# A change to a kernel

A Trainium2 kernel in Tile. Each change is traced through the code before it is run; then its result is given, and at the end why.

## The inputs

From the reference program:

~~~python
D_MODEL = 1024
BATCH = 1
SEQ = 512
DEPTH = 1
D_MIX = D_MODEL
N_MIXERS = 4
GROUP_W = D_MIX // N_MIXERS
HEAD_DIM = 64
N_HEADS_G = GROUP_W // HEAD_DIM
SSD_STATE = 128
SSD_CONV = 4
SSD_CHUNK = 128
RWKV_DECAY_LORA = 32
RWKV_A_LORA = 32
RWKV_GATE_LORA = 64
RWKV_GN_EPS = 64e-5
GLA_DK = GROUP_W // 2
GLA_HEAD_K = GLA_DK // N_HEADS_G
GLA_GATE_LORA = 16
GLA_GATE_TAU = 16.0
GLA_CHUNK = 64
MLSTM_CONV = 4
MLSTM_CHUNK = 64
N_EXPERTS = 32
TOP_K = 4
D_EXPERT = D_MODEL
SWIGLU_LIMIT = 7.0
SWIGLU_ALPHA = 1.702
EXPERT_BLOCK = 128
PLE_DIM = 256
DEEPNORM_ALPHA = (2 * DEPTH) ** 0.25
DEEPNORM_BETA = (8 * DEPTH) ** -0.25
LN_EPS = 1e-5
NORM_EPS = 1e-5
SSD_SPLITS = (GROUP_W, GROUP_W, SSD_STATE, SSD_STATE, N_HEADS_G)
RWKV_SPLITS = (GROUP_W, GROUP_W, GROUP_W, RWKV_DECAY_LORA, RWKV_A_LORA, RWKV_GATE_LORA)
GLA_SPLITS = (GLA_DK, GLA_DK, GROUP_W, GLA_GATE_LORA, GROUP_W)
MLSTM_SPLITS = (GROUP_W, GROUP_W, GROUP_W, N_HEADS_G, N_HEADS_G, GROUP_W)
~~~

The reference program's inputs, by name, type and shape:

~~~text
x: float32 [1, 512, 1024]
p: float32 [1, 1, 512, 256]
w_in: float32 [1, 1024, 3484]
w_out: float32 [1, 1024, 1024]
ln1_g: float32 [1, 1024]
ln1_b: float32 [1, 1024]
ssd_conv_w: float32 [1, 4, 512]
ssd_conv_b: float32 [1, 512]
ssd_a_log: float32 [1, 4]
ssd_dt_bias: float32 [1, 4]
ssd_d: float32 [1, 4]
ssd_norm_g: float32 [1, 256]
rwkv_mu: float32 [1, 896]
rwkv_w0: float32 [1, 256]
rwkv_w_up: float32 [1, 32, 256]
rwkv_a0: float32 [1, 256]
rwkv_a_up: float32 [1, 32, 256]
rwkv_g_up: float32 [1, 64, 256]
rwkv_k_k: float32 [1, 256]
rwkv_k_a: float32 [1, 256]
rwkv_r_k: float32 [1, 4, 64]
rwkv_ln_g: float32 [1, 256]
rwkv_ln_b: float32 [1, 256]
gla_gate_up: float32 [1, 16, 128]
gla_gate_b: float32 [1, 128]
gla_norm_g: float32 [1, 256]
mlstm_conv_w: float32 [1, 4, 512]
mlstm_conv_b: float32 [1, 512]
mlstm_i_b: float32 [1, 4]
mlstm_f_b: float32 [1, 4]
mlstm_norm_g: float32 [1, 256]
router_w: float32 [1, 1024, 32]
router_b: float32 [1, 32]
exp_w_gu: float32 [1, 32, 1024, 2048]
exp_b_gu: float32 [1, 32, 2048]
exp_w_down: float32 [1, 32, 1024, 1024]
exp_b_down: float32 [1, 32, 1024]
ple_gate_w: float32 [1, 1024, 1024]
ple_proj: float32 [1, 256, 1024]
ln2_g: float32 [1, 1024]
ln2_b: float32 [1, 1024]
~~~

## The kernel

This version passes the check below. Parts that the changes do not touch are left out, as marked.

~~~python
import math
from contextlib import ExitStack
import concourse.bass as bass
import concourse.tile as tile
from concourse import mybir
from concourse._compat import with_exitstack
F32 = mybir.dt.float32
F32R = mybir.dt.float32r
BF = mybir.dt.bfloat16
I32 = mybir.dt.int32
U32 = mybir.dt.uint32
AF = mybir.ActivationFunctionType
ALU = mybir.AluOpType
PSUM = bass.MemoryType.PSUM
DRAM = bass.MemoryType.DRAM
ALPHA = 2.0 ** 0.25
T = 512
D = 1024
E = 32
NT = 4
KT = 8
C0 = math.exp(-0.5)
SLOTS = {"rb": 14, "xh": 8, "wr": 2, "wh": 2, "wl": 2, "zb": 4, "zc": 7, "yy": 2, "rc": 4, "rd": 6, "mc": 5, "md": 4}
BANKS = {"r": 2, "o": 1, "p": 2, "m": 3}
RING2 = 8
RING3, XG, AB = 8, 2, 2
CAP = 96
NS = CAP // 32
OPT = {"conv": ("sx0",), "lnt": ("vv","va","aa","va"), "lov": ("zb",), "pl": (0,5,8,13,16,21), "pt": (), "em": 20, "wk": 6, "ml": 0, "hold": 0, "gm": (0,), "pe": 0, "order": "SABZDIgvLqmoM", "wm": (10,8,0), "bn": (), "ad": (), "rb": (2,0,3), "pf": {(0,1):15}, "ex": 4, "xq": 1, "aq": 1,  "ap": 2, "t1": (8,8), "pa": 1,  "op": ((2,1),(0,))}
EMPTY = 4096.0
BLOCKS = ["lora", "rk0", "rk1", "rr0", "rr1", "rv0", "rv1", "small", "sx0", "sx1", "sB", "sC",
          "mq0", "mq1", "mk0", "mk1", "gq", "gk"]
BI = {n: i for i, n in enumerate(BLOCKS)}
GROUPS = ["sz", "go", "mv", "gv", "mo"]
GI = {n: i for i, n in enumerate(GROUPS)}
PV = {}
def _pv(name, n):
    PV[name] = (sum(w for _, w in PV.values()), n)
# ... lines 39 to 41 left out
NPV = sum(w for _, w in PV.values())
@with_exitstack
def tile_hybrid_trunk(ctx: ExitStack, tc: tile.TileContext, A, out, dbg=None):
    nc = tc.nc
    v, s, g, pe, sy = nc.vector, nc.scalar, nc.gpsimd, nc.tensor, nc.sync
    const = ctx.enter_context(tc.tile_pool(name="const", bufs=1))
    dram = ctx.enter_context(tc.tile_pool(name="dram", bufs=1, space=DRAM))
    ident = const.tile([128, 128], F32, name="ident")
# ... lines 50 to 52 left out
    ones = const.tile([128, 128], F32, name="ones")
    v.memset(ones, 1.0)
    tri = const.tile([128, 128], F32, name="tri")
    g.affine_select(out=tri, in_=ones, compare_op=ALU.is_ge, fill=0.0, base=0,
                    pattern=[[1, 128]], channel_multiplier=-1)
    x1d = dram.tile([T, D], F32, name="x1d")
    accd = dram.tile([T, D], F32, name="accd")
    ovt = dram.tile([128, E + 2], F32, name="ovt")
    ove = dram.tile([128, 1], I32, name="ove")
    R = {
        "rankm": const.tile([128, NT, E], F32, name="rankm"),
        "aux": const.tile([128, NT, E, 5], BF, name="aux"),
        "cnt": const.tile([128, E], F32, name="cnt"),
        "biasd": dram.tile([96, 3 * D], BF, name="biasd"),
        "sel": const.tile([96, E], BF, name="sel"),
        "iota": const.tile([128, 128], BF, name="iota"), "iota3": const.tile([128, NS, 4, 32], BF, name="iota3"),
        "row": const.tile([128, 1], F32, name="row"), "auxi": const.tile([128, NT, 2], BF, name="auxi"), "mx": const.tile([128, NT, 8], F32, name="mx"), "oh": const.tile([128, NT, 4, E], BF, name="oh"),
    }
    rbp = ctx.enter_context(tc.tile_pool(name="rbp", bufs=1, side="right"))
# ... lines 72 to 76 left out
def _rsqrt(nc, pool, y, x, scale, eps, name):
    v = nc.vector
    z, a = pool.tile(y.shape, F32, name=name + "z"), pool.tile(y.shape, F32, name=name + "a")
# ... lines 80 to 84 left out
        for _ in range(3):
# ... lines 86 to 91 left out
    for _ in range(3):
# ... lines 93 to 95 left out
def mixers(tc, nc, A, rbp, dram, mix, ctx, ident, ones, tri, x1d, accd, R, dbg):
    v, s, g, pe, sy = nc.vector, nc.scalar, nc.gpsimd, nc.tensor, nc.sync
    mp = mix.enter_context(tc.tile_pool(name="mp", bufs=1))
    wk = mix.enter_context(tc.tile_pool(name="wk", bufs=1))
    wq = mix.enter_context(tc.tile_pool(name="wq", bufs=1))
    early = ExitStack()
    wrp = ctx.enter_context(tc.tile_pool(name="wrp", bufs=1, side="right"))
    wz = early.enter_context(tc.tile_pool(name="wz", bufs=1, side="right"))
    pg = mix.enter_context(tc.tile_pool(name="pg", bufs=1, space=PSUM))
    def tl(tag, shape, name, dtype=F32):
        return {"rb": rbp, "zb": wz, "zc": wz, "rd": wz, "wr": wrp, "yy": wq, "rc": wq, "mc": wq}.get(tag, wk).tile(shape, dtype, name=name, tag=tag, bufs=SLOTS[tag])
    def ps(tag, name):
        return pg.tile([128, 512], F32, name=name, tag=tag, bufs=BANKS[tag])
    def mm(o, l, r, start=True, stop=True, **kw):
        pe.matmul(o, l, r, start=start, stop=stop, **kw)
    def flat(t):
        return t.rearrange("p a b -> p (a b)")
    W2 = [128, 2, 512]
    def split(src, shape, name, hi="wh", lo="wl", raw="wr"):
        w = tl(raw, shape, name)
        sy.dma_start(w, src)
        wh, wl = tl(hi, shape, name + "h", F32R), tl(lo, shape, name + "l", F32R)
        s.activation(wh, w, AF.Copy)
        (v if (raw if raw == "zb" else name[:2]) in OPT["lov"] else g).tensor_sub(wl, w, wh.bitcast(F32))
        return wh, wl
    def wsplit(i):
        return split(A["wA"][i], [128, KT, 128], "w")
    def warm(n):
        p = ps("m", "warm")
        for _ in range(n):
            mm(p, wt[:, 0:128], wt)
    wt = mp.tile([128, 512], BF, name="wt")
# ... lines 128 to 132 left out
    pv = mp.tile([128, NPV], F32, name="pv")
    tv = mp.tile([128, 16], F32, name="tv")
    up = mp.tile([128, 256], F32, name="up")
    gup = mp.tile([128, 128], F32, name="gup")
    gv = mp.tile([128, 4, 256], F32, name="gv")
# ... lines 138 to 141 left out
    def P(name, i=0, t=pv):
        o, n = PV[name]
        assert i < n
        return t[:, o + i:o + i + 1]
    omu = mp.tile([128, 7], F32, name="omu")
    v.tensor_scalar(omu, pv[:, 0:7], -1.0, 1.0, op0=ALU.mult, op1=ALU.add)
    pvh = mp.tile([128, NPV], F32, name="pvh")
    v.tensor_scalar(pvh, pv, 0.5, None, op0=ALU.mult)
    H = lambda name, i=0: P(name, i, pvh)
    kb = mp.tile([128, 2], F32, name="kb")
# ... lines 152 to 160 left out
    m64 = mp.tile([128, 2, 64], F32, name="m64")
# ... lines 162 to 167 left out
    mbd = mp.tile([128, 128], F32, name="mbd")
    g.tensor_copy(mbd, tri)
    g.memset(mbd[0:64, 64:128], 0.0)
    idb, neg = mp.tile([128, 128], BF, name="idb"), mp.tile([128, 128], BF, name="neg")
    v.tensor_copy(idb, ident)
    v.tensor_scalar(neg, tri, -1.0, 1e9, op0=ALU.add, op1=ALU.mult)
    def masked4(p):
        mm(p, idb, neg[:, None].to_broadcast([128, 4, 128]), start=False, stop=True, skip_group_check=True)
    def proj(name):
        i = BI[name]
        wh, wl = w0 if i == 0 else wsplit(i)
        p = ps("p", "pj")
        n = 0
        for a, b in ((wh, xh), (wl, xh), (wh, xl)):
            for k in range(KT):
                if i == 0 and n in (2, 4, 6):
                    warm(OPT["wm"][1])
                mm(p, a[:, k], b[k // 2][:, k % 2], start=(n == 0), stop=(n == 3 * KT - 1))
                n += 1
        return p
    def projt(name):
        i = GI[name]
        w = [split(A["wT"][i, h], [128, 4, 256], "w") for h in range(2)]
        for c in range(NT):
            tk = slice(128 * c, 128 * c + 128)
            p = ps("p", "pt")
            n = 0
            for a, b in ((0, xh), (1, xh), (0, xl)):
                for k in range(KT):
                    mm(p[:, 0:256], b[k // 2][:, k % 2, tk], w[k // 4][a][:, k % 4], start=(n == 0), stop=(n == 3 * KT - 1))
                    n += 1
            yield p[:, 0:256]
    Y = {}
    def finish_tm(name, k, i, y, tag, pt="m"):
        if k // 2 not in Y:
            Y[k // 2] = (tl(tag, W2, name + "h", F32R), tl(tag, W2, name + "l", F32R))
# ... lines 204 to 211 left out
        if dbg is not None and name in dbg:
            sy.dma_start(dbg[name][128 * i:128 * i + 128], y)
    def rsqrt(y, x, scale, eps, name):
        _rsqrt(nc, mp, y, x, scale, eps, name)
    def shift_mix(p, i, dst):
        s.activation(dst, p, AF.Copy, scale=omu[:, i:i + 1])
        v.scalar_tensor_tensor(dst[:, 1:], p[:, :511], P("mu", i), dst[:, 1:], op0=ALU.mult, op1=ALU.add)
    HP = [(j, p, slice(64 * p, 64 * p + 64)) for j in range(2) for p in range(2)]
    def rwkv():
        lo = tl("rc", [128, 512], "lo")
# ... lines 222 to 247 left out
        ep, em, eex = tl("rb", W2, "ep"), tl("rb", W2, "em"), sgw
        s.activation(ep, cs, AF.Exp, scale=-C0 / 2)
        s.activation(em, cs, AF.Exp, scale=C0 / 2)
# ... lines 251 to 265 left out
        AR = [tl("rb", [128, 8, 2, 64], f"AR{j}") for j in range(2)]
        KB = [tl("rb", [128, 8, 2, 64], f"KB{j}") for j in range(2)]
# ... lines 268 to 272 left out
        pend = mp.tile([128, 2, 8, 1], F32, name="pend")
# ... lines 274 to 277 left out
        G = [tl("rb", [128, 2, 4, 2, 64], f"G{i}") for i in range(NT)]
        gd = dram.tile([2, NT, 2, 4, 32, 32], F32, name="gd")
# ... lines 280 to 319 left out
        td = [dram.tile([2, 2, 32, 512], F32, name=f"td{n}") for n in range(2)]
        for t_, src in zip(td, (Tx, Tn)):
            sy.dma_start(t_.rearrange("q d b n -> (q d b) n"), flat(src))
        AQ = tl("rb", [128, 32, 32], "AQ")
# ... lines 324 to 343 left out
        SS = mp.tile([128, 2, 2, 2, 64], F32, name="SS", tag="SS")
        g.memset(SS, 0.0)
        SP = mp.tile([128, 2, 64], F32, name="SP")
        def turned(c):
            tk = slice(64 * c, 64 * c + 64)
            KT_, VU = tl("rd", [128, 256], "KT"), tl("rd", [128, 4, 64], "VU")
            p_ = ps("o", "kT")
            for j in range(2):
                pe.transpose(p_[:, 128 * j:128 * j + 128], KB[j][:, c].rearrange("p a b -> p (a b)"), ident)
                pe.transpose(p_[0:64, 256 + 128 * j:384 + 128 * j], rv_[:, j, tk], ident)
            s.activation(KT_, p_[:, 0:256], AF.Copy)
            s.activation(VU[0:64].rearrange("p a b -> p (a b)"), p_[0:64, 256:512], AF.Copy)
            return KT_, VU
        ahead = turned(0)
        for c in range(8):
            i, cc = c // 2, c % 2
            S0, S1 = SS[:, c % 2], SS[:, (c + 1) % 2]
            KT_, VU = ahead
            if c < 7:
                ahead = turned(c + 1)
            W = tl("rd", [128, 4, 64], "W")
# ... lines 365 to 397 left out
            mu = mp.tile([128, 3, 4], F32, name=f"rmu{i}")
# ... lines 399 to 437 left out
    Z = {}
    q8 = lambda n: mp.tile([128, NT, 8], F32, name=n)
    q4 = lambda n: mp.tile([128, NT, 4], F32, name=n)
    def bc4(ap):
        return ap[:, None].to_broadcast([128, NT, 4])
    def group(name, fn, tag="zb"):
        t_ = Z[name] = tl(tag, [128, NT, 256], "z_" + name)
        for i, p in enumerate(projt(name)):
            if fn == "value":
                s.activation(t_[:, i], p, AF.Copy)
            else:
                s.activation(t_[:, i], p, AF.Tanh, scale=0.5)
            if fn == "silu":
                v.scalar_tensor_tensor(t_[:, i], t_[:, i], 1.0, p, op0=ALU.add, op1=ALU.mult)
    def small():
# ... lines 453 to 491 left out
        Z["la"], Z["ge"], Z["eq"] = la, ge, eq
    def wide(src, name, tag="mc"):
        t = tl(tag, [128, NT, 4, 32], name)
        g.memset(t, 0.0)
        v.tensor_copy(t[:, :, :, 0], src)
        return t.rearrange("p i h c -> p i (h c)")
    def rows_of(src, name, pt, tag):
        w = wide(src, name + "w", tag)
        p = ps(pt, name)
        for c in range(NT):
            pe.transpose(p[:, 128 * c:128 * c + 128], w[:, c], ident)
        return p
    def cols_of(rows, name, pt):
        p = ps(pt, name)
        for c in range(NT):
            pe.transpose(p[:, 128 * c:128 * c + 128], rows[:, 128 * c:128 * c + 128], ident)
        return p.rearrange("p (i h c) -> p i h c", i=NT, h=4)[:, :, :, 0]
    h64_ = lambda t: t.rearrange("p (h d) -> p h d", d=64)
    def ssd():
        sp = Z["sp"]
        xs, Bf, Cf = Z["xs"], Z["Bf"], Z["Cf"]
        sA, adt = mp.tile([128, 4], F32, name="sA"), q4("adt")
# ... lines 514 to 518 left out
        ac = mp.tile([128, 2, NT, 4], F32, name="ac")
# ... lines 520 to 526 left out
        prev = mp.tile([128, 2, 4, 64], F32, name="prev")
        for c in range(NT):
# ... lines 529 to 572 left out
            sq, sr = tl("md", [128, 256], "sq"), mp.tile([128, 2], F32, name=f"srs{c}")
# ... lines 574 to 577 left out
    def mlstm():
# ... lines 579 to 589 left out
        for i in reversed(range(NT)):
# ... lines 591 to 622 left out
            rd = mp.tile([128, 5, 4], F32, name=f"rd{i}")
# ... lines 624 to 640 left out
    def gla():
# ... lines 642 to 663 left out
        for c in range(7):
            i, cp = c // 2, c % 2
            r = slice(64 * cp, 64 * cp + 64)
            for h in range(4):
                mm(pc[cp][32 * h:32 * h + 32, 64 * i:64 * i + 64], kdt[r, i, 32 * h:32 * h + 32],
# ... lines 669 to 673 left out
        for c in range(NT):
            tk = slice(128 * c, 128 * c + 128)
            p = ps("m", "ga")
            for i in range(2):
# ... lines 678 to 685 left out
            for cp in range(2):
                if c == 0 and cp == 0:
                    continue
                t64 = slice(128 * c + 64 * cp, 128 * c + 64 * cp + 64)
                for h in range(4):
                    mm(po[64 * cp:64 * cp + 64, 64 * h:64 * h + 64], qb[h // 2][:, h % 2, t64], gs[:, 2 * c + cp],
# ... lines 692 to 695 left out
            gr = mp.tile([128, 2, 4], F32, name=f"grs{c}")
# ... lines 697 to 702 left out
    def biases():
        it = tl("md", [128, 128], "it", I32)
        g.iota(it, pattern=[[1, 128]], base=1, channel_multiplier=0)
        v.tensor_copy(R["iota"], it)
        for c in range(4):
            v.tensor_copy(R["iota3"][:, :, c], R["iota"][:, 0:CAP].rearrange("p (s t) -> p s t", t=32))
        v.tensor_scalar(i32f, it[:, 0:E], -1.0, None, op0=ALU.add)
        g.iota(it[:, 0:1], pattern=[[1, 1]], base=0, channel_multiplier=1)
        v.tensor_copy(R["row"], it[:, 0:1])
        v.tensor_copy(trib, tri)
# ... lines 713 to 718 left out
        for c in range(6):
            cc = slice(512 * c, 512 * c + 512)
            b0, bb = tl("mc", [96, 512], "b0"), tl("md", [96, 512], "bb", BF)
            for q in range(3):
                sy.dma_start(b0[32 * q:32 * q + 32], A["bias"][:, cc])
            s.activation(bb, b0, AF.Copy)
            for n in (64, 32):
                g.tensor_sub(b0[0:n], b0[0:n], bb[0:n])
                s.activation(bb[0:n], b0[0:n], AF.Copy)
            sy.dma_start(R["biasd"][:, cc], bb)
    late = dbg is None or "x1" in dbg or "acc" in dbg
    xt, L = [], {}
    def residual():
# ... lines 732 to 737 left out
        L["rb"] = mp.tile([128, E], F32, name="rb")
        sy.dma_start(L["rb"], A["rb"].to_broadcast([128, E]))
        lnT = mp.tile([128, 2, KT], F32, name="lnT")
        sy.dma_start(lnT, A["lnT"])
# ... lines 742 to 748 left out
        L["rs"] = mp.tile([128, E], F32, name="rsum")
        v.tensor_add(L["rb"], L["rb"], p[:, 0:E])
        s.activation(L["rs"], p[:, E:2 * E], AF.Copy)
        for i in range(NT):
            xt.append(tl("xh", [128, D], f"xt{i}"))
            sy.dma_start(xt[i], A["xt"][:, i])
            s.activation(xt[i], xt[i], AF.Copy, scale=ALPHA)
    def mixed(p, i, kq, w, first, last):
        tk = slice(128 * i, 128 * i + 128)
        for kk in range(2):
            for y, u in ((0, 0), (1, 0), (0, 1)):
                mm(p, Y[kq][y][:, kk, tk], w[u][:, kk], start=(first and kk + y + u == 0), stop=(last and kk + u == 2))
    def added(p, i, h, total=None):
        hs = slice(512 * h, 512 * h + 512)
        if total is None:
            v.tensor_add(xt[i][:, hs], xt[i][:, hs], p)
        else:
            v.scalar_tensor_tensor(xt[i][:, hs], p, 1.0, xt[i][:, hs], op0=ALU.mult, op1=ALU.add, accum_out=total)
    def wout(h, kq, *tags):
        return split(A["wO"][h, kq], [128, 2, 512], "wo", *tags)
    seq = ["rb"] * 7 + ["r2"] * RING2 + ["rb"] * (SLOTS["rb"] - 9) + ["wr"] * 2 + ["r3"] * RING3 + ["rb"] * 2
    room = {**SLOTS, "r2": RING2, "r3": RING3, "pp": NT}
    def raw(look=False):
        n = R["n"]
        if n < len(seq) + OPT["ex"]:
            tag = (seq[:-2] + ["pp"] * OPT["ex"] + seq[-2:])[n]
        else:
            tag = seq[(n - OPT["ex"]) % len(seq)]
        if look:
            return tag, R["at"].get(tag, 0) % room[tag]
        R["n"] += 1
        R["at"][tag] = R["at"].get(tag, 0) + 1
        return R["pools"][tag].tile([128, D], F32, name="w", tag=tag, bufs=room[tag])
    def ahead(n):
        for _ in range(n):
            R["taken"].append(raw(look=True))
            w = raw()
            sy.dma_start(w, A["we"][0, len(R["pre"])])
            R["pre"].append(w)
    R["pre"], R["raw"], R["n"], R["at"], R["taken"] = [], raw, 0, {}, []
    R["peek"] = lambda: raw(look=True)
    def outproj():
        for h in range(2):
            banks = {}
            for n, kqs in enumerate(((2, 1), (0,))):
                w = [wout(h, kq) for kq in kqs]
                ahead(OPT["pf"].get((n, h), 0))
                for i in reversed(range(NT)):
                    if n == 0:
                        banks[i] = ps("pr"[i % 2], "mix")
                    for kq, u in zip(kqs, w):
                        mixed(banks[i], i, kq, u, kq == 2, kq == 0 and not (h == 1 and OPT["hold"]))
                    if n == 1 and not (h == 1 and OPT["hold"]):
                        added(banks[i], i, h)
        return banks
    mx = R["mx"]
    mi = mp.tile([128, NT, 8], U32, name="mi")
    st = mp.tile([128, NT, 2], F32, name="st")
    ag = mp.tile([128, NT, 2], F32, name="ag")
    rs = mp.tile([128, NT, 2], F32, name="rs")
    mskb = mp.tile([128, NT, E], BF, name="mskb")
    i32f = mp.tile([128, E], F32, name="i32f")
    trib, onb = mp.tile([128, 128], BF, name="trib"), mp.tile([128, 128], BF, name="onb")
    def norm1(i):
        for h in range(2):
            if h == 1 and OPT["hold"]:
                p = banks[i]
                mixed(p, i, 3, w3[h], False, True)
            else:
                p = ps("m" if OPT["hold"] else "pr"[(i + h) % 2], "mix")
                mixed(p, i, 3, w3[h], True, True)
            added(p, i, h, st[:, i, h:h + 1])
        v.tensor_scalar(ag[:, i, 0:1], st[:, i, 0:1], st[:, i, 1:2], -1.0 / D, op0=ALU.add, op1=ALU.mult)
        s.activation(mp.tile([128, D], BF, name="dev", tag="SS"), xt[i], AF.Square, bias=ag[:, i, 0:1], accum_out=ag[:, i, 1:2])
        rsqrt(rs[:, i, 0:1], ag[:, i, 1:2], 1.0 / D, 1e-5, f"ln{i}")
    def apply1(i):
        for h in range(2):
            y, hs = xt[i][:, 512 * h:512 * h + 512], slice(512 * h, 512 * h + 512)
            ln = OPT["lnt"][i][h]
            if ln == "v":
                v.scalar_tensor_tensor(y, y, ag[:, i, 0:1], L["ln1_g"][:, hs], op0=ALU.add, op1=ALU.mult)
                v.scalar_tensor_tensor(y, y, rs[:, i, 0:1], L["ln1_b"][:, hs], op0=ALU.mult, op1=ALU.add)
            else:
                if ln == "a":
                    v.tensor_mul(rs[:, i, 1:2], ag[:, i, 0:1], rs[:, i, 0:1])
                    s.activation(y, y, AF.Identity, scale=rs[:, i, 0:1], bias=rs[:, i, 1:2])
                else:
                    g.tensor_scalar(y, y, ag[:, i, 0:1], rs[:, i, 0:1], op0=ALU.add, op1=ALU.mult)
                g.tensor_mul(y, y, L["ln1_g"][:, hs])
                g.tensor_add(y, y, L["ln1_b"][:, hs])
        L["x", i] = (s if OPT["xq"] else sy).dma_start(x1d[128 * i:128 * i + 128], xt[i]).ins
        if i and OPT["aq"] == 0:
            (s if OPT["xq"] else sy).dma_start(accd[128 * i:128 * i + 128], xt[i])
        if dbg is not None and "acc" not in dbg:
            sy.dma_start(dbg["x1"][128 * i:128 * i + 128], xt[i])
    def router(i):
        lgt, oh = L["lgt"], R["oh"]
        xT = tl("xh", [128, KT, 128], "xT")
        for h in range(2):
            p = ps("m", "x1T")
            for k in range(4):
                pe.transpose(p[:, 128 * k:128 * k + 128], xt[i][:, 512 * h + 128 * k:512 * h + 128 * k + 128], ident)
            s.activation(flat(xT[:, 4 * h:4 * h + 4]), p, AF.Copy)
        p = ps("m", "lg")
        for k in range(KT):
            mm(p[:, 0:E], xT[:, k], L["rwg"][:, k], start=(k == 0), stop=(k == KT - 1))
        v.scalar_tensor_tensor(lgt[:, i], L["rs"], ag[:, i, 0:1], p[:, 0:E], op0=ALU.mult, op1=ALU.add)
        v.scalar_tensor_tensor(lgt[:, i], lgt[:, i], rs[:, i, 0:1], L["rb"], op0=ALU.mult, op1=ALU.add)
        v.max(mx[:, i], lgt[:, i])
        v.max_index(mi[:, i], mx[:, i], lgt[:, i])
        v.tensor_tensor(oh[:, i], i32f[:, None].to_broadcast([128, 4, E]),
                        mi[:, i, 0:4, None].to_broadcast([128, 4, E]), op=ALU.is_equal)
        with nc.allow_low_precision(reason="sums of one 1 and three 0"):
            v.tensor_reduce(mskb[:, i], oh[:, i].rearrange("p a e -> p e a"), axis=mybir.AxisListType.X, op=ALU.add)
    rwkv()
    v.tensor_scalar(gv[:, 1:4], gv[:, 1:4], 0.5, None, op0=ALU.mult)
    def xs():
        Z["xs"] = [conv(f"sx{j}", "scw", "scb", j) for j in range(2)]
    def bc():
        Z["Bf"] = conv("sB", "scw", "scb", 2)
        Z["Cf"] = conv("sC", "scw", "scb", 3)
    def go():
        group("go", "silu")
        for i in range(NT):
            g.tensor_mul(Z["go"][:, i], Z["go"][:, i], gv[:, 2])
    def qk():
        for nm, i in (("mq", 0), ("mk", 2)):
            Z[nm] = tl("rb", W2, nm)
            for j in range(2):
                conv(f"{nm}{j}", "mcw", "mcb", i + j, Z[nm][:, j])
    def mvs():
        Z["mv"] = mp.tile([128, NT, 4, 65], F32, name="mv")
        g.memset(Z["mv"][:, :, :, 64:65], 1.0)
        for i, p in enumerate(projt("mv")):
            s.activation(Z["mv"][:, i, :, 0:64], h64_(p), AF.Copy)
    todo = {"S": small, "A": xs, "B": bc, "Z": lambda: group("sz", "silu"), "D": ssd, "I": biases, "g": go,
            "v": lambda: group("gv", "value"), "L": gla, "q": qk, "m": mvs, "o": lambda: group("mo", "tanh", "rb"),
            "M": mlstm}
    for c in OPT["order"]:
        todo[c]()
    early.close()
    R["bp"] = ctx.enter_context(tc.tile_pool(name="bp", bufs=1, side="right"))
    R["bias"] = R["bp"].tile([96, 3 * D], BF, name="bias")
    R["ring2"] = ctx.enter_context(tc.tile_pool(name="ring2", bufs=RING2, side="right"))
    R["pools"] = {"rb": rbp, "wr": wrp, "r2": R["ring2"]}
    if late:
        residual()
# ... lines 896 to 898 left out
        sy.dma_start(R["bias"], R["biasd"])
    if not late:
        return
    for i in reversed(range(NT)):
# ... lines 903 to 910 left out
    if OPT["aq"] >= 2:
        with tc.issue_after(L["x", 0]):
            for i in reversed(range(OPT["aq"] - 2, NT)):
                s.dma_start(accd[128 * i:128 * i + 128], xt[i])
    p = ps("r", "rank")
    for i in range(NT):
# ... lines 917 to 923 left out
def moe(ctx, tc, nc, A, ident, rbp, R, x1d, accd, ovt, ove, out, dbg):
    v, s, g, pe, sy = nc.vector, nc.scalar, nc.gpsimd, nc.tensor, nc.sync
    ring2, bias = R["ring2"], R["bias"]
    xp = ctx.enter_context(tc.tile_pool(name="xp", bufs=1))
    xg = [xp.tile([128, NS, 256], F32, name=f"xg{i}", tag=f"xg{i}") for i in range(XG)]
    g.memset(xg[0], 0.0)
    ep = ctx.enter_context(tc.tile_pool(name="ep", bufs=1))
    hp = ctx.enter_context(tc.tile_pool(name="hp", bufs=1))
    dp = ctx.enter_context(tc.tile_pool(name="dp", bufs=2))
    R["pools"]["r3"] = ctx.enter_context(tc.tile_pool(name="ring3", bufs=RING3))
    tp = ctx.enter_context(tc.tile_pool(name="tp", bufs=1))
    R["pools"]["pp"] = tp
    ppt = []
    pp = ctx.enter_context(tc.tile_pool(name="pp", bufs=1, space=PSUM))
    def bank(tag, name):
        return pp.tile([128, 512], F32, name=name, tag=tag, bufs={"tr": 2, "gu": 3, "dn": 3}[tag])
    x1q, accq = (t.rearrange("t (c n) -> (t c) n", c=4) for t in (x1d, accd))
    ixs = ep.tile([128, E, NS], I32, name="ixs")
    gate = ep.tile([128, E, NS], F32, name="gate")
    off = ep.tile([128, 1], F32, name="off")
    for c in range(4):
        g.memset(off[32 * c:32 * c + 32], 4 * EMPTY + c)
    def onehots(e, pool):
        pt = pool.tile([128, NT, NS, 128], BF, name="pt")
        for i in range(NT):
            v.tensor_scalar(pt[:, i].rearrange("p s c -> p (s c)"), R["iota3"].rearrange("p s c t -> p (s c t)"),
                            R["rankm"][:, i, e:e + 1], None, op0=ALU.is_equal)
        return pt
    def place(e, src):
        t = dp.tile([128, NS], F32, name="tok")
        v.tensor_add(t, src[:, :, 0], src[:, :, 1])
        return v.tensor_scalar(ixs[:, e], t, 4.0, off, op0=ALU.mult, op1=ALU.add)
    def picked(pt, rhs, n):
        p = bank("tr", "tr")
        m = None
        for s_ in range(NS):
            for i in range(NT):
                m = ordered(pe.matmul(p[:, 8 * s_:8 * s_ + n], pt[:, i, s_], rhs(i), start=(s_ == 0 and i == 0),
                                      stop=(s_ == NS - 1 and i == NT - 1), skip_group_check=True))
        d = dp.tile([128, NS, 5], F32, name="d")
        v.tensor_copy(d[:, :, 0:n], p[:, 0:8 * NS].rearrange("p (a b) -> p a b", b=8)[:, :, 0:n])
        return m, d
    state = {"pin": False}
    def ordered(m):
        if state["pin"]:
            tc.keep_in_program_order(m)
        return m
    def first():
        m, d = picked(onehots(0, ep), lambda i: R["auxi"][:, i], 2)
        x = place(0, d)
        return m.ins, x.ins, load(0)
    def gates():
        mx, oh = R["mx"], R["oh"]
        gt, gs = ep.tile([128, NT, 4], F32, name="gt"), ep.tile([128, NT], F32, name="gs")
        v.tensor_tensor(gt, mx[:, :, 0:4], mx[:, :, 0:1].to_broadcast([128, NT, 4]), op=ALU.subtract)
        s.activation(gt, gt, AF.Exp)
        v.tensor_reduce(gs, gt, axis=mybir.AxisListType.X, op=ALU.add)
        v.reciprocal(gs, gs)
        v.scalar_tensor_tensor(gt, gt, 1.0 / ALPHA, gs[:, :, None].to_broadcast([128, NT, 4]), op0=ALU.mult, op1=ALU.mult)
        og = dp.tile([128, NT, 4, E], F32, name="og", bufs=1)
        v.tensor_tensor(og, oh, gt[:, :, :, None].to_broadcast([128, NT, 4, E]), op=ALU.mult)
        gw = ep.tile([128, NT, E], F32, name="gw")
        v.tensor_reduce(gw, og.rearrange("p t a e -> p t e a"), axis=mybir.AxisListType.X, op=ALU.add)
        for q in range(2):
            g.tensor_copy(R["aux"][:, :, :, q], R["auxi"][:, :, q:q + 1].to_broadcast([128, NT, E]))
        for q in range(2, 5):
            v.tensor_copy(R["aux"][:, :, :, q], gw)
            if q < 4:
                v.tensor_sub(gw, gw, R["aux"][:, :, :, q])
    def dispatch(e):
        _, d = picked(onehots(e, dp), lambda i: R["aux"][:, i, e], 5)
        if e:
            place(e, d)
        t = dp.tile([128, NS], F32, name="gsum")
        v.tensor_add(t, d[:, :, 2], d[:, :, 3])
        v.tensor_add(gate[:, e], t, d[:, :, 4])
    def load(e):
        for s_ in range(NS):
            last = g.indirect_dma_start(out=xg[e % XG][:, s_], out_offset=None, in_=x1q,
                                        in_offset=bass.IndirectOffsetOnAxis(ap=ixs[:, e, s_:s_ + 1], axis=0),
                                        bounds_check=4 * T - 1, oob_is_err=False).ins
        return last
    ring, kept, waits = [], {}, {}
    def unit(tag_of, src):
        if R["pre"]:
            ring.append(R["pre"].pop(0))
            return True
        tag, n = R["peek"]()
        old = waits.get((tag, n))
        if old is not None and not kept[old]:
            return False
        w = R["raw"]()
        sy.dma_start(w, src)
        waits[tag, n] = len(ring)
        ring.append(w)
        return True
    srcs = []
    for e in range(E):
        if e == OPT["em"]:
            srcs += [A["pT"], A["pproj"][0], A["pproj"][1]]
        srcs += [A["we"][e, u] for u in range(24)]
    base = lambda e: 24 * e + (3 if e >= OPT["em"] else 0)
    npre = len(R["pre"])
    for i, (tag, n) in enumerate(R["taken"]):
        waits[tag, n] = i
    def pump():
        while len(ring) < len(srcs) and unit(None, srcs[len(ring)]):
            pass
    for i in range(len(srcs)):
        kept[i] = False
    def used(i):
        kept[i] = True
        pump()
    def turned(sources, name):
        p = bank("tr", "tr")
        out = []
        for n, src in enumerate(sources):
            for j in range(2):
                ordered(pe.transpose(p[:, 256 * n + 128 * j:256 * n + 128 * j + 128], src[:, 128 * j:128 * j + 128], ident))
        for n, nm in enumerate(name):
            t = hp.tile([128, 2, 128], F32, name=nm, tag=nm[0], bufs=2 * NS)
            s.activation(t.rearrange("p a b -> p (a b)"), p[:, 256 * n:256 * n + 256], AF.Copy)
            out.append(t)
        return out
    def xq(e, s_):
        return xg[e % XG][:, s_]
    def opened(e, tag, o, w):
        p = bank(tag, tag)
        sel = R["sel"][:, e:e + 1].to_broadcast([96, 32])
        for c in range(4):
            with tc.issue_after(mm0) if e == 0 else ExitStack():
                ordered(pe.matmul(p[32 * c:32 * c + 32, 0:w], sel, bias[:, o + w * c:o + w * c + w], start=True, stop=False,
                                  tile_position=(0, 32 * c)))
        return p
    def up(p, e, xT, ks, last):
        for k in ks:
            for c in range(4):
                w = ring[base(e) + 2 * k + c // 2][:, 512 * (c % 2):512 * (c % 2) + 512]
                ordered(pe.matmul(p[32 * c:32 * c + 32], xT[:, k % 2, 32 * (k // 2):32 * (k // 2) + 32], w,
                                  start=False, stop=(k == KT - 1), tile_position=(0, 32 * c)))
            if last:
                used(base(e) + 2 * k)
                used(base(e) + 2 * k + 1)
    def down(p, e, hT, ks, last):
        m = None
        for k in ks:
            for c in range(4):
                w = ring[base(e) + 16 + k][:, 256 * c:256 * c + 256]
                m = ordered(pe.matmul(p[32 * c:32 * c + 32, 0:256], hT[:, k % 2, 32 * (k // 2):32 * (k // 2) + 32], w,
                                      start=False, stop=(k == KT - 1), tile_position=(0, 32 * c)))
            if last:
                used(base(e) + 16 + k)
        return m
    def swiglu(p):
        a, b, c = (dp.tile([128, 256], F32, name=n, tag=n, bufs=AB) for n in "abc")
        v.tensor_scalar(a, p[:, 0:256], 7.0, None, op0=ALU.min)
        s.activation(c, a, AF.Sigmoid, scale=1.702)
        v.tensor_scalar(b, p[:, 256:512], 7.0, -7.0, op0=ALU.min, op1=ALU.max)
        v.scalar_tensor_tensor(b, b, 1.0, a, op0=ALU.add, op1=ALU.mult)
        v.tensor_mul(b, b, c)
        return b
    def put(e, s_, p):
        y = dp.tile([128, 256], F32, name="y", bufs=4)
        last = s.activation(y, p[:, 0:256], AF.Copy, scale=gate[:, e, s_:s_ + 1]).ins
        x = g.indirect_dma_start(out=accq, out_offset=bass.IndirectOffsetOnAxis(ap=ixs[:, e, s_:s_ + 1], axis=0),
                                          in_=y, in_offset=None, compute_op=ALU.add, bounds_check=4 * T - 1,
                                          oob_is_err=False).ins
        for o in added if s_ else ():
            tc.declare_no_dep(x, o, reason="groups of one expert's slots hold different tokens, so they add to different rows")
        if not s_:
            added.clear()
        added.append(x)
        return last, x
    added = []
    def embed():
        at = base(OPT["em"]) - 3
        pT, *pw = ring[at:at + 3]
        for i in range(NT):
            ppt.append(tp.tile([128, D], F32, name=f"pp{i}", tag="pp", bufs=NT))
            tk = slice(128 * i, 128 * i + 128)
            for h in range(2):
                p = bank("gu", "emb")
                n = slice(512 * h, 512 * h + 512)
                for k in range(2):
                    ordered(pe.matmul(p, pT[:, 512 * k:512 * k + 512][:, tk], pw[k][:, n], start=(k == 0), stop=(k == 1)))
                s.activation(ppt[i][:, n], p, AF.Copy)
        for i in range(3):
            used(at + i)
    def blocks():
        fl, pos, M = (ep.tile([128, 4, E], F32, name=n) for n in ("ofl", "opos", "oM"))
        for b in range(4):
            v.tensor_scalar(fl[:, b], R["cnt"], 128.0 * b + CAP, None, op0=ALU.is_gt)
        f2 = lambda t: t.rearrange("p a b -> p (a b)")
        on = ep.tile([128, 4 * E], F32, name="oon")
        v.memset(on, 1.0)
        v.tensor_tensor_scan(f2(pos), on, f2(fl), 0.0, op0=ALU.mult, op1=ALU.add)
        tot = ep.tile([128, 1], I32, name="otot")
# ... lines 1121 to 1123 left out
        tab = ep.tile([128, E + 2], F32, name="otab")
# ... lines 1125 to 1130 left out
        idx = ep.tile([128, E], F32, name="oidx")
        v.scalar_tensor_tensor(idx, R["iota"][:, 0:E], -1.0, tab[:, 0:E], op0=ALU.add, op1=ALU.mult)
        v.tensor_reduce(tab[:, E + 1:E + 2], idx, axis=mybir.AxisListType.X, op=ALU.add)
        ei = ep.tile([128, 1], I32, name="oei")
# ... lines 1135 to 1137 left out
        row = ep.tile([1, 128], I32, name="orow")
        sy.dma_start(row, ove.rearrange("p o -> o p"))
        return tot, row
    def overflow(then):
        with tc.tile_pool(name="ov", bufs=1) as ov:
            n = nc.values_load(tot[0:1, 0:1], min_val=0, max_val=24)
            with tc.For_i(0, n, 1) as j:
                e = nc.values_load(row[0:1, bass.ds(j, 1)], engines=[mybir.EngineType.SP], min_val=0, max_val=E - 1)
                tab = ov.tile([128, E + 2], F32, name="tab")
                sy.dma_start(tab, ovt[bass.ds(j, 1)].to_broadcast([128, E + 2]))
                w32 = ov.tile([128, NT, E], F32, name="w32")
                rk = ov.tile([128, NT, 4], F32, name="rk")
# ... lines 1150 to 1156 left out
                ax = ov.tile([128, NT, 5], BF, name="ax")
                v.tensor_copy(ax[:, :, 0:2], R["auxi"])
                v.tensor_copy(ax[:, :, 2:5], rk[:, :, 1:4])
                pt = ov.tile([128, NT, 128], BF, name="pt")
                p = bank("tr", "tr")
                for i in range(NT):
                    v.tensor_scalar(pt[:, i], R["iota"], rk[:, i, 0:1], None, op0=ALU.is_equal)
                    pe.matmul(p[:, 0:5], pt[:, i], ax[:, i], start=(i == 0), stop=(i == NT - 1))
                d = ov.tile([128, 8], F32, name="d")
                gi_ = ov.tile([128, 1], I32, name="gi")
# ... lines 1167 to 1170 left out
                def big(name):
                    return ring2.tile([128, D], F32, name=name, tag="r2", bufs=RING2)
                x = big("x")
                g.memset(x, 0.0)
                g.indirect_dma_start(out=x, out_offset=None, in_=x1d,
                                     in_offset=bass.IndirectOffsetOnAxis(ap=gi_, axis=0),
                                     bounds_check=T - 1, oob_is_err=False)
                def turn_(src, n, name):
                    t = big(name).rearrange("p (k t) -> p k t", t=128)
                    for h in range(n // 4):
                        p = bank("tr", "tr")
                        for k in range(4):
                            pe.transpose(p[:, 128 * k:128 * k + 128], src[:, 512 * h + 128 * k:512 * h + 128 * k + 128],
                                         ident)
                        v.tensor_copy(t[:, 4 * h:4 * h + 4].rearrange("p a b -> p (a b)"), p)
                    return t
                def product(ps, xT, units, view, o):
                    for k in range(KT):
                        wt = big("wt")
                        sy.dma_start(wt[:, None], A["we"][bass.ds(e, 1), units[k]].rearrange("o p n -> p o n"))
                        for i in range(2):
                            pe.matmul(ps[i], xT[:, k], view(wt, i), start=(k == 0), stop=(k == KT - 1))
                    bb = big("bb")
                    sy.dma_start(bb, A["bias"][bass.ds(e, 1), o:o + D].to_broadcast([128, D]))
                    for i in range(2):
                        t = view(bb, i)
                        v.tensor_add(t, t, ps[i].rearrange("p (c n) -> p c n", n=256))
                    return bb
                gl_ = lambda t, i: t.rearrange("p (c g n) -> p c g n", c=2, g=2)[:, :, i]
                dn_ = lambda t, i: t.rearrange("p (i c n) -> p i c n", i=2, c=2)[:, i]
                xT = turn_(x, KT, "xT")
                act = big("act")
# ... lines 1203 to 1215 left out
                v.tensor_scalar(y, y, d[:, 3:4], None, op0=ALU.mult)
                g.indirect_dma_start(out=accd, out_offset=bass.IndirectOffsetOnAxis(ap=gi_, axis=0),
                                     in_=y, in_offset=None, compute_op=ALU.add, bounds_check=T - 1, oob_is_err=False)
                then()
# ... lines 1220 to 1222 left out
    xT = turned([xq(0, 0), xq(0, 1)], ["x0", "x1"]) + turned([xq(0, 2)], ["x2"])
    with tc.issue_after(ix0), tc.issue_after(ld0):
        n = T if OPT["aq"] == 1 else 128 if OPT["aq"] == 0 else 128 * (OPT["aq"] - 2)
        if n:
            g.dma_start(accd[0:n], x1d[0:n])
        for t in xg[1:]:
            g.memset(t, 0.0)
        gates()
    for e in range(E):
        more = e + 1 < E
        pu = opened(e, "gu", 0, 512)
        up(pu, e, xT[0], range(KT), False)
# ... lines 1235 to 1237 left out
        h1 = swiglu(pu)
        if e == 0:
            dispatch(0)
            dispatch(1)
            load(1)
            tot, row = blocks()
        if e + 2 < E:
            dispatch(e + 2)
        if e and e + 1 < E:
            load(e + 1)
        pu = opened(e, "gu", 0, 512)
        up(pu, e, xT[2], range(4), True)
        hT = turned([h0, h1], ["h0", "h1"])
        up(pu, e, xT[2], range(4, KT), True)
        h2 = swiglu(pu)
        if e == OPT["em"]:
            embed()
        pd = [opened(e, "dn", 2048, 256) for _ in range(2)]
        down(pd[0], e, hT[0], range(KT), False)
        put(e, 0, pd[0])
        down(pd[1], e, hT[1], range(4), False)
        nxt = turned([xq(e + 1, 0), xq(e + 1, 1)], ["x0", "x1"]) if more else []
        t = turned([h2] + [xq(e + 1, 2)] * more, ["h2", "x2"][:1 + more])
        hT += t[:1]
        xT = nxt + t[1:]
        down(pd[1], e, hT[1], range(4, KT), False)
        put(e, 1, pd[1])
        pd.append(opened(e, "dn", 2048, 256))
        down(pd[2], e, hT[2], range(KT), True)
        last, put_ = put(e, 2, pd[2])
    state["pin"] = False
    turn = [0]
    def weights(src, pools, q=sy):
        turn[0] += 1
        w = ring2.tile([128, D], F32, name="w", tag="r2", bufs=RING2)
        q.dma_start(w, src)
        hi, lo = (pools[i][0].tile([128, D], F32R, name=x, tag=pools[i][1], bufs=pools[i][2]) for i, x in enumerate(("wh", "wl")))
        s.activation(hi, w, AF.Copy)
        (g if turn[0] % 8 in OPT['pt'] else v).tensor_sub(lo, w, hi.bitcast(F32))
        return hi, lo
    r3 = R["pools"]["r3"]
    def transposed(src):
        hi, lo = (r3.tile([128, KT, 128], F32R, name="h" + x, tag="r3", bufs=RING3) for x in "hl")
        for h in range(2):
            p = bank("tr", "tr")
            for k in range(4):
                pe.transpose(p[:, 128 * k:128 * k + 128], src[:, 512 * h + 128 * k:512 * h + 128 * k + 128], ident)
            p = p.rearrange("p (k t) -> p k t", t=128)
            s.activation(hi[:, 4 * h:4 * h + 4], p, AF.Copy, scale=ALPHA)
            v.scalar_tensor_tensor(lo[:, 4 * h:4 * h + 4], p, ALPHA, hi[:, 4 * h:4 * h + 4].bitcast(F32), op0=ALU.mult,
                                   op1=ALU.subtract)
        return hi, lo
    p = bank("gu", "warm")
    for _ in range(36):
        tc.keep_in_program_order(pe.matmul(p, R["iota"], R["oh"].rearrange("p i a e -> p (i a e)"), start=True, stop=True))
    with tc.issue_after(last), tc.issue_after(put_):
        wg = [weights(A["pgw"][k], ((rbp, "rb", SLOTS["rb"]),) * 2 if k < SLOTS["rb"] // 2 else ((r3, "r3", RING3),) * 2,
                      q=sy if k < OPT["wk"] else g) for k in range(KT)]
    tl = ctx.enter_context(tc.tile_pool(name="tl", bufs=1))
    l2 = []
    def finish():
        hs = []
        for i in range(NT):
            hs.append(ring2.tile([128, D], F32, name=f"h{i}", tag="r2", bufs=RING2))
            for n, q in ((slice(0, 512), sy), (slice(512, D), s)):
                d = q.dma_start(hs[i][:, n], accd[128 * i:128 * i + 128, n]).ins
                hl = d if q is sy else hl
            if dbg is not None and "acc" in dbg:
                sy.dma_start(dbg["acc"][128 * i:128 * i + 128], hs[i])
        if not l2:
            l2.extend(xp.tile([128, D], F32, name=n, tag=f"xg{i}") for i, n in enumerate(("l2g", "l2b")))
            for t_, n in zip(l2, ("ln2_g", "ln2_b")):
                with tc.issue_after(hl):
                    sy.dma_start(t_, A[n].to_broadcast([128, D]))
        for i in range(NT):
            hT = transposed(hs[i])
            cuts = [slice(0, 512), slice(512, D)] if i < NT - 1 else [slice(0, 512), slice(512, 768), slice(768, D)]
            st = tl.tile([128, 3, 6], F32, name="st", bufs=2)
            q = None
            for h, n in enumerate(cuts):
                w = n.stop - n.start
                p = bank("gu", "gu")[:, :w]
                with tc.issue_after(q) if i and h else ExitStack():
                    for k in range(KT):
                        (xh, xl), (wh, wl) = [t[:, k] for t in hT], [t[:, n] for t in wg[k]]
                        pe.matmul(p, xh, wh, start=(k == 0), stop=False)
                        pe.matmul(p, xl, wh, start=False, stop=False)
                        q = pe.matmul(p, xh, wl, start=False, stop=(k == KT - 1)).ins
                a = dp.tile([128, 512], F32, name="sg", tag="gs"[h % 2] + "t", bufs=1)[:, :w]
                s.activation(a, p, AF.Sigmoid)
                v.tensor_mul(a, a, ppt[i][:, n])
                v.scalar_tensor_tensor(hs[i][:, n], hs[i][:, n], ALPHA, a, op0=ALU.mult, op1=ALU.add)
                v.bn_stats(st[:, h], hs[i][:, n])
            ag = tl.tile([128, 4], F32, name="ag", bufs=2)
            v.bn_aggr(ag[:, 0:2], st[:, 0:len(cuts)].rearrange("p a b -> p (a b)"))
            _rsqrt(nc, tl, ag[:, 2:3], ag[:, 1:2], 1.0, 1e-5, f"ln2{i}")
            for h in range(2):
                n = slice(512 * h, 512 * h + 512)
                v.scalar_tensor_tensor(hs[i][:, n], hs[i][:, n], ag[:, 0:1], l2[0][:, n], op0=ALU.subtract, op1=ALU.mult)
                v.scalar_tensor_tensor(hs[i][:, n], hs[i][:, n], ag[:, 2:3], l2[1][:, n], op0=ALU.mult, op1=ALU.add)
                sy.dma_start(out[0, 128 * i:128 * i + 128, n], hs[i][:, n])
    finish()
    overflow(finish)
_INS = ['x', 'p', 'w_in', 'w_out', 'ln1_g', 'ln1_b', 'ssd_conv_w', 'ssd_conv_b', 'ssd_a_log', 'ssd_dt_bias', 'ssd_d',
# ... lines 1342 to 1345 left out
_OUTS = [((1, 512, 1024), 'float32')]
def _lay_out(inp, experts=True):
# ... lines 1348 to 1365 left out
    small[:, 96:112] = w[:, o_gl + 512:o_gl + 528]
    wa = np.stack([small if n == "small" else w[:, cols[n]:cols[n] + 128] for n in BLOCKS])
    r["wA"] = wa.reshape(len(BLOCKS), KT, 128, 128).transpose(0, 2, 1, 3)
    wt = np.stack([w[:, cols[n]:cols[n] + 256] for n in GROUPS])
    r["wT"] = wt.reshape(len(GROUPS), 2, 4, 128, 256).transpose(0, 1, 3, 2, 4)
    r["gv"] = np.concatenate([np.repeat(a["ssd_d"][0], 64), a["ssd_norm_g"][0], a["gla_norm_g"][0],
                              a["mlstm_norm_g"][0]])[None]
    f = lambda z, n: z.reshape(n, 128).T
    pv = [f(a["rwkv_mu"][0], 7), f(a["rwkv_w0"][0], 2), f(a["rwkv_a0"][0], 2), f(a["rwkv_k_k"][0], 2),
          f(a["rwkv_k_a"][0], 2), f(a["rwkv_r_k"][0].reshape(-1), 2), f(a["rwkv_ln_g"][0], 2),
# ... lines 1376 to 1386 left out
    r["rw"] = a["router_w"][0].reshape(KT, 128, E).transpose(1, 0, 2)
    for o, n in (("rb", "router_b"), ("ln1_g", "ln1_g"), ("ln1_b", "ln1_b"), ("ln2_g", "ln2_g"), ("ln2_b", "ln2_b")):
        r[o] = a[n]
    r["lnT"] = np.stack([a[n][0].reshape(KT, 128).T for n in ("ln1_g", "ln1_b")], 1)
# ... lines 1391 to 1396 left out
    r["pproj"] = a["ple_proj"][0].reshape(2, 128, D)
    r["pgw"] = a["ple_gate_w"][0].reshape(KT, 128, D)
    return {k: np.ascontiguousarray(v) for k, v in r.items()}
def kernel(**inputs):
# ... lines 1401 to 1406 left out
    arrays, A = {}, {}
    for name, a in _lay_out({n: inputs[n] for n in _INS}).items():
        arrays[f"in_{name}_dram"] = a
        A[name] = nc.dram_tensor(f"in_{name}_dram", a.shape, _mybir.dt.from_np(a.dtype), kind="ExternalInput").ap()
    outs = []
    for i, (shape, dtype) in enumerate(_OUTS):
        dt = _mybir.dt.from_np(_np.dtype(dtype))
        outs.append(nc.dram_tensor(f"out_{i}_dram", shape, dt, kind="ExternalOutput").ap())
    with _tile.TileContext(nc, schedule_with_timeline_sim=True) as tc:
        tile_hybrid_trunk(tc, A, *outs)
    r = _run(nc, [arrays], core_ids=[0])
    return r.results[0]["out_0_dram"]
~~~

## The check

Each version is built for the chip and then run in the instruction-level simulator with its race detector on. The run must end, and the outputs must be finite and agree with the reference within bounds. A version can fail by a data race, a semaphore race, a deadlock, NaN or inf, wrong values, a read of memory that it has not written, or a refusal by the build. The simulator fills memory that was never written with NaN and refuses most reads of bytes that still belong to an earlier tile. Tile gives a tile its slot at its first write; tiles of one tag take their slots in the order in which the code first writes them, while other ready work may be reordered; a deadlock over slots is found when the kernel is built. The race detector takes semaphore waits and drains, with what follows from them, as order. Queue order serves between TensorE's matmuls and transposes, except in the row-tile case below; on another engine it does not order a compute instruction's write after an earlier compute instruction's read, whatever the distance. It also counts as data races, when nothing orders them, two engines on one PSUM bank and 32-partition quadrant, reads included; two matmuls from different row tiles of one tiling mode into one bank and quadrant; and two Pool instructions in which different Q7 cores both read or both write the same 16 partitions, the cores being counted from each operand's start partition. A wait on an engine's compute instruction covers its earlier compute instructions. Most reads of SBUF or PSUM bytes last written under another tensor's name are refused, padding included.

## Change 1, to the kernel above

~~~diff
--- before.py
+++ after.py
@@ -964,6 +964,15 @@
         v.tensor_copy(d[:, :, 0:n], p[:, 0:8 * NS].rearrange("p (a b) -> p a b", b=8)[:, :, 0:n])
         return m, d
     state = {"pin": False}
+    wg = []
+    def gateweights(n):
+        for k in range(len(wg), len(wg) + n):
+            w = ring[base(E - 1) - KT + k]
+            pool, tag, n_ = (R["pools"]["r3"], "r3", RING3) if k == 0 else (rbp, "rb", SLOTS["rb"])
+            hi, lo = (pool.tile([128, D], F32R, name=x, tag=tag, bufs=n_) for x in ("wh", "wl"))
+            s.activation(hi, w, AF.Copy)
+            v.tensor_sub(lo, w, hi.bitcast(F32))
+            wg.append((hi, lo))
     def ordered(m):
         if state["pin"]:
             tc.keep_in_program_order(m)
@@ -1021,8 +1030,10 @@
     for e in range(E):
         if e == OPT["em"]:
             srcs += [A["pT"], A["pproj"][0], A["pproj"][1]]
+        if e == E - 1:
+            srcs += [A["pgw"][k] for k in range(KT)]
         srcs += [A["we"][e, u] for u in range(24)]
-    base = lambda e: 24 * e + (3 if e >= OPT["em"] else 0)
+    base = lambda e: 24 * e + (3 if e >= OPT["em"] else 0) + (KT if e == E - 1 else 0)
     npre = len(R["pre"])
     for i, (tag, n) in enumerate(R["taken"]):
         waits[tag, n] = i
@@ -1262,19 +1273,13 @@
         xT = nxt + t[1:]
         down(pd[1], e, hT[1], range(4, KT), False)
         put(e, 1, pd[1])
+        if not more:
+            gateweights(4)
         pd.append(opened(e, "dn", 2048, 256))
         down(pd[2], e, hT[2], range(KT), True)
-        last, put_ = put(e, 2, pd[2])
+        put(e, 2, pd[2])
+    gateweights(KT - 4)
     state["pin"] = False
-    turn = [0]
-    def weights(src, pools, q=sy):
-        turn[0] += 1
-        w = ring2.tile([128, D], F32, name="w", tag="r2", bufs=RING2)
-        q.dma_start(w, src)
-        hi, lo = (pools[i][0].tile([128, D], F32R, name=x, tag=pools[i][1], bufs=pools[i][2]) for i, x in enumerate(("wh", "wl")))
-        s.activation(hi, w, AF.Copy)
-        (g if turn[0] % 8 in OPT['pt'] else v).tensor_sub(lo, w, hi.bitcast(F32))
-        return hi, lo
     r3 = R["pools"]["r3"]
     def transposed(src):
         hi, lo = (r3.tile([128, KT, 128], F32R, name="h" + x, tag="r3", bufs=RING3) for x in "hl")
@@ -1288,20 +1293,16 @@
                                    op1=ALU.subtract)
         return hi, lo
     p = bank("gu", "warm")
-    for _ in range(36):
+    for _ in range(32):
         tc.keep_in_program_order(pe.matmul(p, R["iota"], R["oh"].rearrange("p i a e -> p (i a e)"), start=True, stop=True))
-    with tc.issue_after(last), tc.issue_after(put_):
-        wg = [weights(A["pgw"][k], ((rbp, "rb", SLOTS["rb"]),) * 2 if k < SLOTS["rb"] // 2 else ((r3, "r3", RING3),) * 2,
-                      q=sy if k < OPT["wk"] else g) for k in range(KT)]
     tl = ctx.enter_context(tc.tile_pool(name="tl", bufs=1))
     l2 = []
     def finish():
         hs = []
         for i in range(NT):
             hs.append(ring2.tile([128, D], F32, name=f"h{i}", tag="r2", bufs=RING2))
-            for n, q in ((slice(0, 512), sy), (slice(512, D), s)):
-                d = q.dma_start(hs[i][:, n], accd[128 * i:128 * i + 128, n]).ins
-                hl = d if q is sy else hl
+            for n in (slice(0, 512), slice(512, D)):
+                hl = sy.dma_start(hs[i][:, n], accd[128 * i:128 * i + 128, n]).ins
             if dbg is not None and "acc" in dbg:
                 sy.dma_start(dbg["acc"][128 * i:128 * i + 128], hs[i])
         if not l2:
~~~

### Trace

1. The diff, hunk by hunk.
 - `wg`, `gateweights(n)`: reads `ring[base(E - 1) - KT + k]`, writes hi/lo F32R tiles in tag r3 (k = 0) or rb (k = 1..7).
 - `srcs`: eight `A["pgw"][k]` sources go in ahead of expert 31.
 - `base`: adds KT for e = 31.
 - Loop tail: `gateweights(4)` before the third `opened`/`down` of expert 31, and `gateweights(KT - 4)` after the loop. `last, put_` and `weights` go.
 - Warm matmuls: 36 become 32. The `issue_after` block that built `wg` goes.
 - `finish`: both halves of `hs[i]` load on `sy`.

2. Indices. Before e = 31, `srcs` holds 24·31 + 3 = 747 entries, so the gate weights are 747..754 and expert 31's units are 755..778. `base(31)` = 744 + 3 + 8 = 755, and `base(E - 1) - KT + k` = 747 + k. For e = 20, base is 483 and `embed` reads 480..482, as before. For e = 30, base is 723 and its last unit is 746. Every index names the intended source.

3. Which slots do they fall in? `seq` has 7 rb, 8 r2, 5 rb, 2 wr, 8 r3, 2 rb: 32 entries. From n = 36 the tag is `seq[(n - 4) % 32]`. For n = 747, 743 % 32 = 7, the first r2 entry; n = 754 gives 14, the last r2 entry. So the gate weights fill exactly the eight r2 slots. Units 755..778 take positions 15..31 and then 0..6: units 0..4 rb, 5..6 wr, 7..14 r3, 15..16 rb, 17..23 rb. All 14 rb slots hold expert 31.

4. Does `pump` load everything before it is indexed? `unit` returns False while `not kept[old]`, with `old` 32 entries back in the steady state. Unit 747 needs 715, which is unit 16 of expert 29 (base 699). Unit 754 needs 722, its unit 23. Unit 755 needs 723 and unit 778 needs 746, so expert 31 replaces exactly expert 30's 24 units. `used(base(e) + 16 + k)` with k = 7 for e = 30 marks 746 and calls `pump`, so `ring` reaches 779 entries before iteration 31 indexes it. No Python index runs past the list.

5. Gate entries 747..754 never get `used`. Could that block `pump`? A block needs a later ring entry in an r2 slot. After 754 only positions 15..31 and 0..6 follow, none r2. The loop ends at `len(srcs)` = 779. The missing calls block nothing.

6. Slots for the first call, `gateweights(4)`: k = 0 takes two r3, k = 1..3 take six rb. At that place `up(pu, e, xT[2], range(4, KT), True)` of e = 31 has been written, so units 0..15 have no later reader in the code: `up` reads units 2k + c//2, at most 15, and `down` reads 16 + k. The rb slots among units 0..15 are 0, 1, 2, 3, 4 and 15: six. The r3 units 7..14 all lie there, so two r3 slots are available. The need for rb is met with none over. If allocation were by rotation, the six oldest rb tiles are those same six.

7. The remaining `down(pd[2], e, hT[2], range(KT), True)` reads units 16..23, written into rb and still held. Does `gateweights(4)` need one of these? By step 6 it does not, so no wait of an earlier tile on a later matmul arises.

8. Second call, after the loop: k = 4..7 take eight rb. The remaining rb tiles are units 16..23: eight. Their last readers are the matmuls of `down(pd[2], e, hT[2], range(KT), True)` of expert 31, written earlier. Total rb: 6 + 8 = 14 = `SLOTS["rb"]`.

9. Does a cycle exist through ACT or DVE? The first four copies wait for the `pgw` loads and for the `up` matmuls of expert 31. Those matmuls need `x2` and the loaded ring, nothing written after the copies. The last four copies wait for `down(pd[2])`, which needs `hT[2]` and a dn bank. The third dn tile takes the third bank of `"dn": 3` once expert 30's `put` copy has read it; that copy is written well before. `put(e, 2, pd[2])` is written ahead of `gateweights(KT - 4)`. No cycle.

10. The sy queue: 747..754 are issued during expert 29's release calls in code order, each waiting on expert 29's down matmuls; 755..778 wait on expert 30. Each wait points to an earlier expert, so the in-order queue progresses.

11. r2 afterwards. `hs` takes four r2 tiles whose first writes come after the gate weights in the code. The gate tiles' readers are `s.activation(hi, w, AF.Copy)` and `v.tensor_sub(lo, w, hi.bitcast(F32))`, both written before `finish`. The slots come free, and release covers both readers. `overflow`'s `big` tiles take the same ring later; part of `overflow` is left out, but no printed line holds a gate r2 tile there.

12. r3 afterwards. `wg[0]` keeps two of eight r3 slots; formerly `wg[7]` did (k < 7 went to rb). `transposed` needs two per token tile: tiles 0..2 fill six, and tile 3 waits for tile 0's matmuls, written earlier in `finish`. The total is unchanged.

13. Who writes the bytes before they are read? The ring tile is written by `sy.dma_start(w, src)` over [128, D]; `_lay_out` gives `pgw` as (KT, 128, D), so `A["pgw"][k]` matches. `hi` is written whole by ACT, `lo` whole by DVE, each under its own name, and `finish` reads `wg[k]` for k = 0..7. `range(len(wg), len(wg) + n)` is evaluated once: 0..3, then 4..7. The product order and values are unchanged.

14. Legality. ACT copy SBUF to SBUF, F32 to F32R; DVE subtract with both inputs at partition 0, hence one quadrant. As the Trainium skill's VectorE page states it, the hang needs two SBUF inputs in different start quadrants, so this subtract cannot be its first party. `OPT['pt']` is empty, so DVE did the subtract before too.

15. Removed block. `issue_after(last)` and `issue_after(put_)` were issue-order edges for the weight code only; data waits come from Tile's tracking. Does any line still use `last`, `put_`, `turn` or `weights`? In the printed lines `last` remains a parameter or local elsewhere; no reader of the deleted names remains.

16. `finish`: could the half moved to `sy` pass the accumulates into `accd`? The Trainium skill's DMA page says that queues do not order a DMA after another's write and that the full completion semaphore does. The declared exceptions in `put` join only one expert's accumulates with each other, not a read of `accd`. The read keeps its tracked dependency on each writer, whatever queue issues it. `hl` is now assigned on every pass, before `tc.issue_after(hl)`, and is a `sy` instruction like the loads placed after it.

17. Warm matmuls: 32 writes with start=True into a gu tile nobody reads; only the count changes. The gate work adds no PSUM access, so no bank meeting is new.

18. Weighing. No fault follows from the printed lines. The riskiest new access is the write of `hi`/`lo` into rb slots before `down(pd[2])`, at an exact fit of six. It is closed by `up(pu, e, xT[2], range(4, KT), True)`, after which units 0..4 and 15 have no reader. The forecast is that the version ends with the same values as before and passes; the residual risk is the exact slot fit at build.

Verdict before the run: it passes the check (chance of passing: 86 in 100).

### Result

The version passed the check. It also gave the right result on a Trainium2 chip.

## Why change 1 passed

A near version deadlocked:

~~~text
DeadlockException: Deadlock detected!
Tile hh_15892 (needed by I-15899, InstActivation from kernel.py::1291) is waiting for a slot of tag 'r3' of pool 'ring3' (bufs=8); all of that tag's slots are held by wh_15766, wh_15770, wh_15774, wh_15778, wl_15767, wl_15771, wl_15775, wl_15779.
Tile tr_15990 (needed by I-15991, InstMatmult from kernel.py::1289) is waiting for a slot of tag 'tr' (without tag= or offset=, a tile's tag is its name) of pool 'pp' (bufs=2); all of that tag's slots are held by tr_15894, tr_15901.
If the tiles on a line above must be live at the same time, raise bufs= for their tag or give some of them another tag.
[cut]
~~~

From that version to this one:

~~~diff
--- before.py
+++ after.py
@@ -969,5 +969,5 @@
         for k in range(len(wg), len(wg) + n):
             w = ring[base(E - 1) - KT + k]
-            pool, tag, n_ = (R["pools"]["r3"], "r3", RING3) if k < RING3 // 2 else (rbp, "rb", SLOTS["rb"])
+            pool, tag, n_ = (R["pools"]["r3"], "r3", RING3) if k == 0 else (rbp, "rb", SLOTS["rb"])
             hi, lo = (pool.tile([128, D], F32R, name=x, tag=tag, bufs=n_) for x in ("wh", "wl"))
             s.activation(hi, w, AF.Copy)
~~~

The deciding place is tag r3 in `finish`. `transposed` takes two r3 tiles ("hh", "hl") for each token tile, while every `wg[k]` is read by `for k in range(KT)` for every token tile and cut. A gate pair put in r3 therefore stays live until the last tile's matmuls.

The line that keeps room is `pool, tag, n_ = (R["pools"]["r3"], "r3", RING3) if k == 0 else (rbp, "rb", SLOTS["rb"])`. It puts one pair in r3, leaving six of eight slots: three hi/lo pairs for the turned tiles, the fourth reusing the first's. The other seven pairs fill the 14 rb slots.

The near version had `k < RING3 // 2`, so k = 0..3 took all eight. Its message shows this: the tile `hh` waits for r3, held by four `wh` and four `wl`. Those are freed only after matmuls that need that same `hh`. The second line, on `tr`, likely follows: the two held `tr` banks have copies into hi/lo still unissued.

The rule, a slot is freed only after its tile's last reader, rests on the message and the code. The kernel before the change kept the same balance: k < 7 went to rb and one pair to r3.

The trace in hindsight. The forecast was right. Step 12 decided it: two of eight r3 slots kept, six left for three pairs, the fourth waiting on matmuls already written; the near version shows zero left is fatal. 

Step 18 named the exact rb fit as the riskiest place. Steps 6 and 8 recount correctly to 6 + 8 = 14, and the build now confirms that fit; but the near version broke on r3, where the margin lay in step 12.

Step 11 leaned on the partly left-out `overflow`. The pass settles the slot doubt for the build and, with the chip run, the values.

To carry over. When long-lived tiles move into a shared ring, subtract those still read by the last consumer from the tag's slots and check that the tiles this consumer itself must allocate in that tag still fit.
